# A change to a kernel

A Trainium2 kernel in raw Bass. Each change is traced through the code before it is run; then its result is given, and at the end why.

## The inputs

From the reference program:

~~~python
D_MODEL = 1024
BATCH = 1
SEQ = 512
DEPTH = 1
D_MIX = D_MODEL
EPS = 1e-6
GLA_HEADS = 4
GLA_DK = D_MODEL // 32
GLA_DV = D_MODEL // 16
GLA_QK = GLA_HEADS * GLA_DK
GLA_W = GLA_HEADS * GLA_DV
GLA_RANK = 16
GLA_TAU = 16.0
GLA_CHUNK = 64
FNET_GROUPS = 4
FNET_DG = D_MODEL // 16
FNET_W = FNET_GROUPS * FNET_DG
MLA_HEADS = 8
MLA_NOPE = D_MODEL // 16
MLA_ROPE = D_MODEL // 32
MLA_V = D_MODEL // 16
MLA_Q_RANK = D_MODEL // 4
MLA_KV_RANK = D_MODEL // 8
MLA_W = MLA_HEADS * MLA_V
ROPE_THETA = 10000.0
Q_BLOCK = 128
IN_SPLITS = (GLA_QK, GLA_QK, GLA_W, GLA_W, GLA_RANK, GLA_RANK, FNET_W, MLA_Q_RANK, MLA_KV_RANK, MLA_ROPE)
IN_WIDTH = GLA_QK * 2 + GLA_W * 2 + GLA_RANK * 2 + FNET_W + MLA_Q_RANK + MLA_KV_RANK + MLA_ROPE
N_GROUPS = 4
EXPERTS_PER_GROUP = 8
N_EXPERTS = N_GROUPS * EXPERTS_PER_GROUP
TOP_K = 2
D_EXPERT = D_MODEL // 4
kernel_name = "hybrid_gla_fnet_mla_hmoe_encoder"
~~~

The reference program's inputs, by name, type and shape:

~~~text
x: float32 [1, 512, 1024]
positions: int32 [1, 512]
norm1_g: float32 [1, 1024]
w_in: float32 [1, 1024, 1472]
gla_wa_f: float32 [1, 16, 128]
gla_ba_f: float32 [1, 128]
gla_wa_b: float32 [1, 16, 128]
gla_ba_b: float32 [1, 128]
gla_norm_g: float32 [1, 64]
fnet_w: float32 [1, 4, 64, 64]
mla_q_norm_g: float32 [1, 256]
mla_w_uq: float32 [1, 256, 768]
mla_kv_norm_g: float32 [1, 128]
mla_w_ukv: float32 [1, 128, 1024]
w_out: float32 [1, 1024, 1024]
norm2_g: float32 [1, 1024]
moe_w_rg: float32 [1, 1024, 4]
moe_b_rg: float32 [1, 4]
moe_w_re: float32 [1, 1024, 32]
moe_b_re: float32 [1, 32]
moe_w_gate: float32 [1, 32, 1024, 256]
moe_w_up: float32 [1, 32, 1024, 256]
moe_w_down: float32 [1, 32, 256, 1024]
final_norm_g: float32 [1024]
~~~

## The kernel

This version passes the check below. Parts that the changes do not touch are left out, as marked.

~~~python
from contextlib import ExitStack
import numpy as np
import concourse.bass as bass
from concourse import mybir
F32 = mybir.dt.float32
I32 = mybir.dt.int32
ALU = mybir.AluOpType
ACT = mybir.ActivationFunctionType
AX = mybir.AxisListType.X
P = 128
D = 1024
S = 512
T = S // P
C = D // P
EPS = 1e-6
GQ, GK, GV, GG, GA, FU, CQ, CKV, KR, W_IN = 0, 128, 256, 512, 768, 800, 1056, 1312, 1440, 1472
GH, GDK, GDV, TAU, CHUNK = 4, 32, 64, 16.0, 64
NCH = S // CHUNK
FREQ = S // 2 + 1
MH, NOPE, ROPE, MV = 8, 64, 32, 64
QD = NOPE + ROPE
HALF = ROPE // 2
NG, EPG, NE, DE = 4, 8, 32, 256
BLOCK = 64
RING = 4
FIRST = RING + 3
PAIRS = NE // 2
EARLY, MIX_TURN = 3, 8
OVB = S // BLOCK
STACK, ONE_UP, SMALL = 65, 65 + NG + NE, 65 + NG + NE + BLOCK
# ... lines 31 to 38 left out
        before = frees[bank]
# ... lines 40 to 130 left out
def attention_item(i):
    pair, half, tile, u = i // 8, i // 4 % 2, i // 2 % 2, i % 2
    return 2 * half + tile, 2 * pair + u, i // 4 % 2, tile, u
def shape_constants():
# ... lines 135 to 146 left out
    tri = np.stack([j < i, np.ones((P, P), bool)], axis=1)
    small = np.zeros((P, SMALL))
# ... lines 149 to 161 left out
def encoder_kernel(nc, d, out):
    ctx = ExitStack()
    with ctx:
        def sb(name, shape, dt=F32):
            return ctx.enter_context(nc.sbuf_tensor(name, shape, dt))
        def sem(name):
            return ctx.enter_context(nc.semaphore(name))
        PLAN, FILLS, FREES = psum_plan()
        x_v = d["x"].rearrange("b (t p) n -> p (b t) n", p=P)
        out_v = out.rearrange("b (t p) n -> p (b t) n", p=P)
# ... lines 172 to 178 left out
        y_d = nc.dram_tensor("y_scratch", (2 * S, D), F32, kind="Internal").ap()
        y_rows = y_d.rearrange("t (h n) -> (t h) n", h=2)
        X = sb("X", [P, T, D])
        MIX = sb("MIX", [P, T, D])
        XT = sb("XT", [P, C * S])
        WO = sb("WO", [P, C * D])
        EW = sb("EW", [P, RING, 3, C * DE])
        G = sb("G", [P, 5632])
        ident = sb("ident", [P, P])
        mask = sb("mask", [P, 2, P], I32)
        tri = sb("tri", [P, 2, P])
        small = sb("small", [P, SMALL])
        pos1 = sb("pos1", [P, T, NE])
        rank = sb("rank", [P, NE])
        wr = sb("wr", [P, C, 64])
# ... lines 194 to 199 stand in the diff
        ba = sb("ba", [P, 2])
        stat = sb("stat", [P, 64])
        ropet = sb("ropet", [P, 2, T, HALF])
        wts = sb("wts", [P, T, 2])
# ... lines 204 to 269 left out
        nm = sb("nm", [P, T * MH])
        rs = sb("rs", [P, T * MH])
        ri = sb("ri", [P, T * MH])
# ... lines 273 to 277 left out
        sqj = view(G, 3584, (D,))
# ... lines 279 to 281 left out
        sel4 = view(G, 3584, (T, 4, BLOCK))
        sel0 = view(G, 2560, (T, 2, BLOCK))
        Y = view(G, 2560, (2, 512))
        hs = view(G, 3584, (2, P))
        hg = view(G, 3840, (2, P))
        hT = view(G, 4096, (2, 2, BLOCK))
# ... lines 288 to 293 stand in the diff
                                                      X[:, 0:2, :].rearrange("p t n -> p (t n)")]
# ... lines 295 to 297 left out
        oh = view(G, 2176, (T, 2, NE))
        lst = G[0:NE, 2048:2304]
        lv = view(G, 4352, (3, NE))
# ... lines 301 to 305 left out
        ypair = view(ywide, 0, (T, 2, D))
        banks = [ctx.enter_context(nc.psum_tensor(f"bank{b}", [P, 512], F32)) for b in range(8)]
# ... lines 308 to 314 left out
        mla_w_landed = sem("mla_w_landed")
# ... lines 316 to 322 stand in the diff
        pool_chain = sem("pool_chain")
        angles_ready = sem("angles_ready")
        tables_ready = sem("tables_ready")
        squares_ready = sem("squares_ready")
# ... lines 327 to 349 left out
        x3_ready = sem("x3_ready")
        ov_tmp = sem("ov_tmp")
        held_done = sem("held_done")
        SQ2, SQ3 = T + 2 * T + GH, 3 * T + 2 * T + GH
# ... lines 354 to 362 left out
        scattered = sem("scattered")
# ... lines 364 to 369 stand in the diff
        row_ready = sem("row_ready")
# ... lines 371 to 374 left out
        gu_landed = [sem(f"gu_landed{s}") for s in range(FIRST)]
        dn_landed = [sem(f"dn_landed{s}") for s in range(FIRST)]
        xe_full = sem("xe_full")
        xe_ready = sem("xe_ready")
        gu_full = sem("gu_full")
# ... lines 380 to 383 left out
        y_full = sem("y_full")
        y_ready = sem("y_ready")
        y_stored = [sem(f"y_stored{s}") for s in range(2)]
# ... lines 387 to 398 left out
        ov_y = sem("ov_y")
# ... lines 400 to 405 stand in the diff
        out_ready = sem("out_ready")
        out_stored = sem("out_stored")
        def open_bank(key):
# ... lines 409 to 411 left out
            return banks[b]
        def close_bank(ins, key):
            ins.then_inc(bank_full[PLAN[key][0]], 1)
        def filled(eng, key):
            b, full, _, _ = PLAN[key]
            eng.wait_ge(bank_full[b], full)
            return banks[b]
        def free_bank(ins, key):
            ins.then_inc(bank_free[PLAN[key][0]], 1)
# ... lines 421 to 426 stand in the diff
                count[0] += 1
# ... lines 428 to 434 stand in the diff
            sp.dma_start(small[:, :], d["c_small"]).then_inc(first_landed, 16)
# ... lines 436 to 438 left out
            sp.dma_start(ident[:, :], d["c_ident"]).then_inc(first_landed, 16)
            sp.dma_start(gain1[:, :], d["norm1_g"][0].rearrange("(p c) -> p c", c=C)).then_inc(first_landed, 16)
            for t in range(T):
                sp.dma_start(X[:, t, :], x_v[:, t, :]).then_inc(x_landed[t], 16)
# ... lines 443 to 449 left out
            for dst, src in ((ba[:, 0:1], d["gla_ba_f"].rearrange("l n -> n l")),
                             (ba[:, 1:2], d["gla_ba_b"].rearrange("l n -> n l")),
                             (gainq[:, :], d["mla_q_norm_g"][0].rearrange("(p c) -> p c", c=2)),
# ... lines 453 to 458 stand in the diff
                             (wr[:, :, 0:NG], d["moe_w_rg"][0].rearrange("(p c) n -> p c n", c=C)),
                             (wr[:, :, NG:NG + NE], d["moe_w_re"][0].rearrange("(p c) n -> p c n", c=C)),
                             (rbias[:, 0:NG], d["moe_b_rg"][0].partition_broadcast(P)),
                             (rbias[:, NG:], d["moe_b_re"][0].partition_broadcast(P))):
# ... lines 463 to 467 left out
            sp.wait_ge(fill_ready, 1)
# ... lines 469 to 474 stand in the diff
                sp.dma_start(fw[r, g // 2, r], d["fnet_w"][0, g]).then_inc(fnet_landed, 16)
# ... lines 476 to 481 left out
            sp.dma_start(g2b, d["norm2_g"][0].partition_broadcast(P)).then_inc(g2_landed, 16)
            sp.dma_start(w_out_sb[:, 0:C // 2], w_out_v[:, 0:C // 2]).then_inc(wout_landed, 16)
            sp.dma_start(w_out_sb[:, C // 2:], w_out_v[:, C // 2:]).then_inc(wout_landed, 16)
            def load_gate_up(place, e):
                one = isinstance(e, int)
                for w, src in enumerate((w_gate_v, w_up_v)):
                    sp.dma_start(gu_at[place][:, w * C * DE:(w + 1) * C * DE],
                                 src[e] if one else src[e].rearrange("e p n -> p (e n)")).then_inc(gu_landed[place], 16)
            def load_down(place, e):
                one = isinstance(e, int)
                sp.dma_start(dn_at[place].rearrange("p (c n) -> p c n", c=2),
                             w_down_v[e] if one else w_down_v[e].rearrange("e p c n -> p (e c) n")).then_inc(dn_landed[place], 16)
            for h in range(MH):
                drained(sp, ("qT", h))
            load_gate_up(2, 2)
            load_down(2, 2)
# ... lines 498 to 503 stand in the diff
            load_gate_up(3, 3)
            for s in (0, 1):
                load_gate_up(s, s)
                load_down(s, s)
            for t in range(T):
                if t == T - 1:
# ... lines 510 to 512 left out
                    load_gate_up(RING + 1, RING + 1)
# ... lines 514 to 516 left out
                sp.dma_start(x2_d[t * P:(t + 1) * P, :], X[:, t, :]).then_inc(x2_stored, 16)
            for t in range(T):
                drained(sp, ("Lf", t))
            load_gate_up(RING + 2, RING + 2)
            sp.wait_ge(pick_done, 1)
            sp.wait_ge(x2_stored, 16 * T)
            load_down(RING + 2, RING + 2)
            sp.wait_ge(nmax_ready, 1)
            load_down(RING + 1, RING + 1)
            sp.wait_ge(gu_full, 1)
            load_gate_up(0, FIRST)
            sp.wait_ge(gu_full, 2)
# ... lines 529 to 549 stand in the diff
                            sp.wait_ge(held_done, e * (OVB * 3) + k * 3 + 1)
                            sp.dma_start(ovl[q * BLOCK:(q + 1) * BLOCK, 0:2],
                                         list_d[bass.ds(e * S + k * BLOCK, BLOCK), :]).then_inc(ov_list, 16)
                        for w, src in enumerate((w_gate_v, w_up_v)):
                            sp.wait_ge(ov_y, e * OVB + k + 1)
# ... lines 555 to 568 stand in the diff
            for t in range(T):
                pe.wait_ge(x_landed[t], 16)
                for c in range(C):
                    if t == 0:
                        open_bank(("xT", c))
                    mm = pe.transpose(banks[PLAN[("xT", c)][0]][:, t * P:(t + 1) * P], X[:, t, c:D:C], ident[:, :])
# ... lines 575 to 640 left out
            for dd in range(2):
                drained(pe, ("kendT", dd))
                for odd in range(2):
                    ps = open_bank(("kv", dd, odd))
                    rows = slice(CHUNK * odd, CHUNK * odd + CHUNK)
# ... lines 646 to 660 left out
            def within_chunks(dd):
                for h in range(GH):
                    open_bank(("att", dd, h))
                for t in range(T):
                    at = slice(t * P, (t + 1) * P)
                    for h in range(GH):
                        rows = slice(GDK * h, GDK * (h + 1))
# ... lines 668 to 734 left out
            for dd in range(2):
                for n in range(1, NCH) if dd == 0 else range(NCH - 1):
                    t, u = n // 2, n % 2
                    for h in range(GH):
                        rows = slice(GDK * h, GDK * (h + 1))
# ... lines 740 to 746 left out
            for kind, i in attention_order():
# ... lines 748 to 765 left out
                else:
                    hp, half = i // 2, i % 2
# ... lines 768 to 784 left out
            for step in OUT_ORDER:
# ... lines 786 to 802 left out
                elif kind == "Lf":
# ... lines 804 to 806 left out
                    for c in range(C):
                        half = slice(64 * (c % 2), 64 * (c % 2) + 64)
# ... lines 809 to 839 left out
            for pair in (1, 2):
# ... lines 841 to 845 left out
                if pair == 1:
                    pe.wait_ge(picked, 2)
                    for half in range(2):
                        tokens(0, half).then_inc(xe_full, 1)
# ... lines 850 to 864 left out
            def down(place, par):
                bank = banks[4 + par]
                wv = dn_at[place].rearrange("p (c n) -> p c n", c=2)
                for m in range(2):
                    for q in range(2):
                        mm = pe.matmul(bank[BLOCK * q:BLOCK * (q + 1), :], hT[:, par, m, :],
                                       wv[:, m, q * 512:(q + 1) * 512], start=(m == 0), stop=(m == 1))
                return mm
            def next_tokens(pair, half):
                pe.wait_ge(xg_scaled, pair)
                pe.wait_ge(xe_ready, 2 * pair - 1 + half)
# ... lines 876 to 881 stand in the diff
                    pe.wait_ge(hg_ready, e - 1)
                gate_up(place, par, e // 2 % 2).then_inc(gu_full, 1)
                if e == 1:
                    pe.wait_ge(list_loaded, 32)
                    ps = open_bank("listT")
                    pe.transpose(ps[:, 0:NE], lst[:, 0::2], ident[0:NE, 0:NE])
                    close_bank(pe.transpose(ps[:, NE:2 * NE], lst[:, 1::2], ident[0:NE, 0:NE]), "listT")
                    drained(pe, "count")
                    last_down(0)
                    for half in range(2):
# ... lines 892 to 898 stand in the diff
                    drained(pe, ("ids", e + 1))
                else:
                    pe.wait_ge(hT_ready, e - 1)
# ... lines 902 to 907 stand in the diff
                pe.wait_ge(hT_ready, e + 1)
                if e >= 2:
                    pe.wait_ge(y_ready, e - 1)
                down(place, e % 2).then_inc(y_full, 1)
            def place_of(e):
                return e % FIRST, e // FIRST + 1
# ... lines 914 to 916 left out
            for e in range(NE):
# ... lines 918 to 925 stand in the diff
                    for c in range(C):
                        mm = pe.transpose(banks[c // 4][:, c % 4 * P:(c % 4 + 1) * P], ovx[:, c:D:C], ident[:, :])
# ... lines 928 to 930 left out
                    gate_up(0, 0, 0).then_inc(ov_gu, 1)
                    pe.wait_ge(ov_hg, n + 1)
# ... lines 933 to 938 stand in the diff
            norms = [0]
            def root_guess(dst, src):
# ... lines 941 to 945 left out
            def square_x(t):
                act.wait_ge(x_landed[t], 16)
                act.activation(junk, X[:, t, :], ACT.Square, accum_out=stat[:, t:t + 1]).then_inc(squares_ready, 1)
                act.wait_ge(squares_ready, t + 1)
# ... lines 950 to 962 left out
            def copy_ckr(t):
# ... lines 964 to 966 left out
                act.activation(squares_out[:, 0:128], ckr[:, t, 0:128], ACT.Square, accum_out=stat[:, 20 + t:21 + t]).then_inc(squares_ready, 1)
                act.wait_ge(squares_ready, T + 2 * t + 1)
                drained(act, ("ucq", t))
                act.activation(squares_out, ucq[:, t, 256:512], ACT.Square, accum_out=stat[:, 16 + t:17 + t]).then_inc(squares_ready, 1)
                act.wait_ge(squares_ready, T + 2 * t + 2)
# ... lines 972 to 1024 left out
            def exponent(i):
# ... lines 1026 to 1029 left out
                free_bank(act.activation(probs[:, i % 4], ps[:, :], ACT.Exp, bias=nm[:, i:i + 1],
                                         accum_out=rs[:, i:i + 1]), ("S", i))
# ... lines 1032 to 1052 left out
            for step in OUT_ORDER:
                kind, t = step[0:2]
                if kind == "out":
                    n = step[2]
                    drained(act, step)
                    act.activation(sqh, X[:, t, n * 512:(n + 1) * 512], ACT.Square,
                                   scale=float(D) ** -0.5, accum_out=rn2[:, t, 4 * n:4 * n + 1]).then_inc(squares_ready, 1)
                    act.wait_ge(squares_ready, SQ2 + 2 * t + n + 1)
# ... lines 1061 to 1074 left out
                elif kind == "pos":
                    act.wait_ge(logit_ready, 2 * t + 1)
                    act.activation(rt[:, t, 1, 0:NG], lg[:, t, 0:NG], ACT.Exp, bias=rt[:, t, 0, 3:4],
                                   accum_out=rt[:, t, 0, 0:1]).then_inc(rexp_ready, 1)
# ... lines 1079 to 1083 left out
            act.activation(xg[0][:, 512:D], banks[1][:, :], ACT.Copy).then_inc(picked, 1)
# ... lines 1085 to 1088 left out
            def expert(e):
                act.wait_ge(gu_full, e + 1)
                if e >= 2:
                    act.wait_ge(hg_ready, e - 1)
                act.activation(hs[:, e % 2], banks[2 + e % 2][:, 0:P], ACT.Silu).then_inc(silu_done, 1)
            def copy_tokens(pair, half):
                act.wait_ge(xe_full, 2 * pair + half + 1)
                act.activation(xeT[:, pair % 2, 4 * half:4 * half + 4],
                               banks[half][:, :].rearrange("p (j s) -> p j s", j=4), ACT.Copy).then_inc(xe_ready, 1)
# ... lines 1098 to 1103 stand in the diff
                                      list_d.rearrange("(e s) o -> e (s o)", e=NE)[:, 0:2 * BLOCK]).then_inc(list_loaded, 16)
                if e == 1:
                    copy_tokens(1, 0)
# ... lines 1107 to 1115 stand in the diff
                        act.activation(xeT[:, 0, 4 * half:4 * half + 4],
                                       banks[half][:, :].rearrange("p (j s) -> p j s", j=4), ACT.Copy).then_inc(ov_xc, 1)
                    act.wait_ge(ov_gu, n + 1)
# ... lines 1119 to 1127 stand in the diff
            link = linker(dve, dve_chain)
            norms = [0]
            def variance(dst, ss, n):
                dve.tensor_scalar(dst, ss, 1.0 / n, EPS, ALU.mult, ALU.add).then_inc(var_ready, 1)
                norms[0] += 1
            def refine(guess, var, tmp, count=None):
# ... lines 1134 to 1136 left out
                link(dve.scalar_tensor_tensor(guess, tmp, 1.5, guess, ALU.add, ALU.mult))
            dve.wait_ge(first_landed, 64)
            dve.tensor_copy(lrow[:, :, :, 0], small[:, 41:49].rearrange("p (t r) -> p t r", t=T)).then_inc(row_ready, 1)
# ... lines 1140 to 1150 left out
            dve.tensor_scalar(kk, kk, float(np.pi / 2), None, ALU.add).then_inc(angles_ready, 1)
# ... lines 1152 to 1154 left out
            dve.wait_ge(squares_ready, T)
# ... lines 1156 to 1174 left out
            dve.wait_ge(consts_landed, 16 * N_CONSTS)
# ... lines 1176 to 1318 left out
            for step in OUT_ORDER:
# ... lines 1320 to 1339 left out
                elif kind == "L":
# ... lines 1341 to 1345 left out
                    dve.tensor_reduce(sc[:, 3:4], lg[:, t, 0:NG], AX, ALU.max, negate=True).then_inc(logit_ready, 1)
# ... lines 1347 to 1354 left out
                    dve.tensor_tensor(mska[:, t], oh[:, t, 0], oh[:, t, 1], ALU.add).then_inc(picks_ready, 1)
                    dve.tensor_tensor(sc[:, 5:6], sc[:, 7:8], sc[:, 6:7], ALU.subtract).then_inc(logit_ready, 1)
                elif kind == "pos":
                    ps = filled(dve, step)
                    link(dve.scalar_tensor_tensor(pos1[:, t], ps[:, 0:NE], 1.0, mska[:, t], ALU.add, ALU.mult))
                    for e in range(2):
                        dve.tensor_scalar(sel0[:, t, e], small[:, ONE_UP:], pos1[:, t, e:e + 1], rn2[:, t, 2:3],
                                          ALU.is_equal, ALU.mult).then_inc(sel_ready, 1)
                    dve.tensor_tensor(sel4[:, t], pos1[:, t, 2:6].unsqueeze(2).to_broadcast([P, 4, BLOCK]),
                                      small[:, ONE_UP:].unsqueeze(1).to_broadcast([P, 4, BLOCK]),
                                      ALU.is_equal).then_inc(sel4_ready, 1)
# ... lines 1366 to 1375 left out
            dve.tensor_copy(xg[0][:, 0:512], banks[0][:, :]).then_inc(picked, 1)
            for pair in (1, 2):
                ps = filled(dve, ("ids", pair))
                link(dve.tensor_scalar(rgla[:, 0, pair:pair + 1], ps[:, 0:1], 0.0, EMPTY, ALU.is_equal, ALU.mult))
                dve.scalar_tensor_tensor(gidx[:, pair:pair + 1], ps[:, 0:1], -1.0, rgla[:, 0, pair:pair + 1],
                                         ALU.add, ALU.add).then_inc(early_idx, 1)
                free_bank(dve.tensor_copy(rslot[:, pair:pair + 1], ps[:, 1:2]), ("ids", pair))
                if pair == 1:
                    dve.wait_ge(xe_full, 1)
# ... lines 1385 to 1393 stand in the diff
                if e >= 2:
                    dve.wait_ge(hT_full, e - 1)
                dve.tensor_tensor(hg[:, e % 2], hs[:, e % 2], banks[2 + e % 2][:, P:2 * P], ALU.mult).then_inc(hg_ready, 1)
            def copy_h(e):
                dve.wait_ge(hT_full, e + 1)
                if e >= 2:
                    dve.wait_ge(y_full, e - 1)
                dve.tensor_copy(hT[:, e % 2].rearrange("p m s -> p (m s)"), banks[6 + e % 2][:, 0:P]).then_inc(hT_ready, 1)
            def copy_y(e):
                dve.wait_ge(y_full, e + 1)
                if e >= 2:
                    dve.wait_ge(y_stored[e % 2], e // 2 * 16)
                dve.tensor_copy(Y[:, e % 2], banks[4 + e % 2][:, :]).then_inc(y_ready, 1)
# ... lines 1407 to 1414 left out
            def read_list():
                ps = filled(dve, "listT")
                link(dve.tensor_copy(lv[:, 2], ps[:, 0:NE]))
                dve.tensor_scalar(sidx[:, :], lv[:, 2], 2.0, small[:, 40:41], ALU.mult, ALU.add).then_inc(idx_ready, 1)
                link(dve.tensor_scalar(lv[:, 0], lv[:, 2], float(S + 1), -float(S), ALU.is_ge, ALU.mult))
                for q in range(2):
                    rows = slice(q * BLOCK, (q + 1) * BLOCK)
                    dve.scalar_tensor_tensor(gidx[rows, 3:PAIRS], lv[rows, 2, 6 + q:NE:2], -1.0, lv[rows, 0, 6 + q:NE:2],
                                             ALU.add, ALU.add).then_inc(idx_ready, 1)
# ... lines 1424 to 1436 stand in the diff
                    scale_tokens((e + 3) // 2)
            copy_y(NE - 1)
            dve.wait_ge(nmax_ready, 1)
            with dve.If(dve.value_load(nmax[0:1, 0:1]) > BLOCK):
                with dve.Fori(0, NE * OVB) as n:
                    dve.wait_ge(ov_list, n * 32 + 32)
                    dve.tensor_scalar(ovl[:, 2:3], ovl[:, 0:1], float(S + 1), -float(S), ALU.is_ge, ALU.mult).then_inc(ov_tmp, 1)
                    dve.tensor_scalar(ov_s[:, :], ovl[:, 0:1], 2.0, small[:, 40:41], ALU.mult, ALU.add).then_inc(ov_idx, 1)
                    dve.wait_ge(ov_tmp, n + 1)
                    dve.scalar_tensor_tensor(ov_g[:, :], ovl[:, 0:1], -1.0, ovl[:, 2:3], ALU.add, ALU.add).then_inc(ov_idx, 1)
# ... lines 1447 to 1449 left out
                    dve.tensor_tensor(hg[:, 0], hs[:, 0], banks[2][:, P:2 * P], ALU.mult).then_inc(ov_hg, 1)
                    dve.wait_ge(ov_hT, n + 1)
                    dve.tensor_copy(hT[:, 0].rearrange("p m s -> p (m s)"), banks[6][:, 0:P]).then_inc(ov_hc, 1)
                    dve.wait_ge(ov_y, n + 2)
                    dve.tensor_copy(Y[:, 0], banks[4][:, :]).then_inc(ov_yc, 1)
            def mean_square(t):
                dve.wait_ge(squares_ready, SQ3 + t + 1)
                variance(stat[:, 52 + t:53 + t], stat[:, 48 + t:49 + t], D)
                dve.wait_ge(var_ready, norms[0])
            def root(t):
                dve.wait_ge(guess_ready, norms[0])
                guess, tmp = stat[:, 56 + t:57 + t], stat[:, 60 + t:61 + t]
                link(dve.tensor_tensor(tmp, guess, guess, ALU.mult))
                link(dve.scalar_tensor_tensor(tmp, tmp, -0.5, stat[:, 52 + t:53 + t], ALU.mult, ALU.mult))
                dve.scalar_tensor_tensor(guess, tmp, 1.5, guess, ALU.add, ALU.mult).then_inc(root_ready, 1)
            def finish(t):
# ... lines 1466 to 1487 stand in the diff
            def hold():
                pool.tensor_tensor(held[:, 0:1], held[:, 1:2], held[:, 1:2], ALU.add).then_inc(held_done, 1)
# ... lines 1490 to 1494 left out
            pool.memset(keep.rearrange("p (n s) -> p n s", s=CHUNK)[:, :, 0:1], 0.0).then_inc(keep_ready, 1)
# ... lines 1496 to 1501 stand in the diff
            pool.memset(att.rearrange("p t h n -> p (t h n)"), 0.0).then_inc(att_zero, 1)
            def rotate(x1, x2, o1, o2, sin, cos, t1, t2, t3, t4):
# ... lines 1504 to 1508 left out
                return pool.tensor_tensor(o2, t3, t4, ALU.add)
            pool.wait_ge(consts_landed, 16 * N_CONSTS)
# ... lines 1511 to 1531 left out
            pool.tensor_tensor(MIX[:, :, 0:256], MIX[:, :, 0:256], vg[:, :, 256:512], ALU.mult).then_inc(gla_out, 1)
# ... lines 1533 to 1540 left out
            def scatter(e):
                pool.wait_ge(y_ready, e + 1)
                pool.indirect_dma_start(y_rows, bass.IndirectOffsetOnAxis(ap=sidx[:, e:e + 1], axis=0),
                                        Y[:, e % 2], None,
                                        bounds_check=4 * S - 1, oob_is_err=False).then_inc(y_stored[e % 2], 16)
# ... lines 1546 to 1550 left out
            pool.wait_ge(x2_stored, 16 * T)
            for pair in (1, 2):
# ... lines 1553 to 1566 stand in the diff
                    hold()
                    pool.indirect_dma_start(ovx, None, x2_d,
# ... lines 1569 to 1571 left out
                    pool.wait_ge(ov_yc, n + 1)
                    hold()
                    pool.indirect_dma_start(y_rows, bass.IndirectOffsetOnAxis(ap=ov_s[:, 0:1], axis=0),
                                            Y[:, 0], None,
                                            bounds_check=4 * S - 1, oob_is_err=False).then_inc(ov_stored, 16)
                    pool.wait_ge(held_done, n * 3 + 3)
# ... lines 1578 to 1584 stand in the diff
def kernel(**inputs):
# ... lines 1586 to 1599 left out
~~~

## The check

Each version is built for the chip and then run in the instruction-level simulator with its race detector on. The run must end, and the outputs must be finite and agree with the reference within bounds. A version can fail by a data race, a semaphore race, a deadlock, NaN or inf, wrong values, a read of memory that it has not written, or a refusal by the build. The simulator fills memory that was never written with NaN and refuses most reads of bytes that still belong to an earlier tile.

## Change 1, to the kernel above

~~~diff
--- before.py
+++ after.py
@@ -194,6 +194,7 @@
         rbias = sb("rbias", [P, NG + NE])
         gain1 = sb("gain1", [P, C])
         gain2 = sb("gain2", [P, C])
+        gainf = sb("gainf", [P, C])
         gainq = sb("gainq", [P, 2])
         gainkv = sb("gainkv", [P, 1])
         gain_gla = sb("gain_gla", [P, GDV])
@@ -288,6 +289,14 @@
         gfb = view(XT, 0, (D,))
         xg = [X[:, 2, :], X[:, 3, :]]
         ovx = MIX[:, 0, :]
+        yzero = MIX[:, 3, 512:D]
+        onehot_held = [MIX[:, i, 0:512].rearrange("p (t d s) -> p t d s", t=T, d=2) for i in range(2)]
+        gf_spread = [MIX[:, i, 512:D].rearrange("p (k c) -> p k c", c=C) for i in (0, 3)]
+        diag_w1 = MIX[:, 1, 512:D].rearrange("p (t n) -> p t n", t=T)
+        diag_w0 = MIX[:, 2, 512:512 + P]
+        slots_held = [MIX[:, 2, 0:512], MIX[:, 3, 0:512]]
+        w_held = ri[:, 0:2 * T].rearrange("p (t e) -> p t e", e=2)
+        tail_sq = ri[:, 2 * T:2 * T + 1]
         gu_at = [EW[:, s, 0:2].rearrange("p w n -> p (w n)") for s in range(RING)]
         gu_at += [MIX[:, :, :].rearrange("p t n -> p (t n)"), WO[:, 0:2 * C * DE], XT[:, 0:2 * C * DE]]
         dn_at = [EW[:, s, 2] for s in range(RING)] + [WO[:, 2 * C * DE:3 * C * DE], G[:, 0:C * DE],
@@ -316,7 +325,8 @@
         dft_landed = sem("dft_landed")
         fnet_landed = sem("fnet_landed")
         wout_landed = sem("wout_landed")
-        gf_landed = sem("gf_landed")
+        gf_full = sem("gf_full")
+        gf_copied = sem("gf_copied")
         krope_copied = sem("krope_copied")
         dve_chain = sem("dve_chain")
         act_chain = sem("act_chain")
@@ -364,6 +374,7 @@
         list_loaded = sem("list_loaded")
         idx_ready = sem("idx_ready")
         nmax_ready = sem("nmax_ready")
+        weights_ready = sem("weights_ready")
         xg_landed = [sem(f"xg_landed{s}") for s in range(2)]
         sel_ready = sem("sel_ready")
         sel4_ready = sem("sel4_ready")
@@ -400,6 +411,15 @@
         ov_yc = sem("ov_yc")
         ov_stored = sem("ov_stored")
         moe_done = sem("moe_done")
+        zero_ready = sem("zero_ready")
+        y_zeroed = sem("y_zeroed")
+        onehot_ready = sem("onehot_ready")
+        diag_ready = sem("diag_ready")
+        spread_ready = sem("spread_ready")
+        slots_full = sem("slots_full")
+        slots_ready = sem("slots_ready")
+        first_added = sem("first_added")
+        sum_full = sem("sum_full")
         pair_landed = [[sem(f"pair_landed{t}_{r}") for r in range(2)] for t in range(T)]
         x_back = [sem(f"x_back{t}") for t in range(T)]
         root_ready = sem("root_ready")
@@ -421,6 +441,8 @@
         def drained(eng, key):
             b, _, _, after = PLAN[key]
             eng.wait_ge(bank_free[b], after)
+        def sum_bank(t):
+            return ((2, 6), (4, 3), (5, 7), (0, 1))[t]
         def linker(eng, chain):
             count = [0]
             def link(ins):
@@ -428,7 +450,7 @@
                 ins.then_inc(chain, 1)
                 eng.wait_ge(chain, count[0])
             return link
-        N_CONSTS = 13
+        N_CONSTS = 14
         block = ctx.enter_context(nc.Block())
         @block.sync
         def _(sp):
@@ -453,6 +475,7 @@
                              (gainkv[:, :], d["mla_kv_norm_g"].rearrange("l n -> n l")),
                              (gain_gla[:, :], d["gla_norm_g"][0].partition_broadcast(P)),
                              (gain2[:, :], d["norm2_g"][0].rearrange("(p c) -> p c", c=C)),
+                             (gainf[:, :], d["final_norm_g"].rearrange("(p c) -> p c", c=C)),
                              (mask[:, :, :], d["c_mask"]),
                              (tri[:, :, :], d["c_tri"]),
                              (rank[:, :], d["c_rank"]),
@@ -469,6 +492,10 @@
             for i in range(2):
                 sp.dma_start(list_d.rearrange("(p n) o -> p (n o)", p=P)[:, i * P:(i + 1) * P],
                              lfill[:, :]).then_inc(list_filled, 16)
+            sp.wait_ge(zero_ready, 1)
+            for b in range(2 * T):
+                sp.dma_start(y_d[b * P:(b + 1) * P, :].rearrange("p (h n) -> p h n", h=2),
+                             yzero.unsqueeze(1).to_broadcast([P, 2, 512])).then_inc(y_zeroed, 16)
             sp.wait_ge(fnetw_zero, 1)
             for g in range(4):
                 r = slice(64 * (g % 2), 64 * (g % 2) + 64)
@@ -498,6 +525,7 @@
             load_down(3, 3)
             for c in range(4):
                 drained(sp, ("mT", c))
+            sp.wait_ge(y_zeroed, 16 * 2 * T)
             load_gate_up(RING, RING)
             for t in range(T):
                 drained(sp, ("O", t))
@@ -529,21 +557,24 @@
             load_gate_up(1, FIRST + 1)
             sp.wait_ge(y_full, 1)
             load_down(0, FIRST)
-            for e in range(FIRST + 2, NE):
+            for e in range(FIRST + 2, NE - 1):
                 sp.wait_ge(gu_full, e - FIRST + 1)
                 load_gate_up(e % FIRST, e)
                 sp.wait_ge(y_full, e - FIRST)
                 load_down((e - 1) % FIRST, e - 1)
+            sp.wait_ge(y_full, NE - FIRST - 1)
+            load_down((NE - 2) % FIRST, NE - 2)
+            sp.wait_ge(gu_full, NE - FIRST)
+            load_gate_up((NE - 1) % FIRST, NE - 1)
             sp.wait_ge(y_full, NE - FIRST)
             load_down((NE - 1) % FIRST, NE - 1)
             sp.wait_ge(xe_full, NE)
             sp.wait_ge(y_full, NE - RING)
-            for t in range(T):
+            for t in (T - 1, 0, 1, 2):
                 sp.dma_start(X[:, t, :], x2_d[t * P:(t + 1) * P, :]).then_inc(x_back[t], 16)
-            sp.dma_start(gfb, d["final_norm_g"].partition_broadcast(P)).then_inc(gf_landed, 16)
             sp.wait_ge(nmax_ready, 1)
-            sp.wait_ge(y_full, NE)
             with sp.If(sp.value_load(nmax[0:1, 0:1]) > BLOCK):
+                sp.wait_ge(y_full, NE)
                 with sp.Fori(0, NE) as e:
                     with sp.Fori(0, OVB) as k:
                         for q in range(2):
@@ -555,14 +586,20 @@
                             sp.dma_start(EW[:, 0, w], src[bass.ds(e, 1)].rearrange("e p n -> p (e n)")).then_inc(ov_w, 16)
                         sp.dma_start(EW[:, 0, 2].rearrange("p (c n) -> p c n", c=2),
                                      w_down_v[bass.ds(e, 1)].rearrange("e p c n -> p (e c) n")).then_inc(ov_w, 16)
-            sp.wait_ge(moe_done, 1)
+                sp.wait_ge(moe_done, 1)
+            for q in range(2):
+                sp.wait_ge(y_stored[q], 16 * (NE // 2 - 1))
             for t in range(T):
                 for r in range(2):
                     sp.dma_start(ypair[:, t, r], y_d[r * S + t * P:r * S + (t + 1) * P, :]).then_inc(pair_landed[t][r], 16)
-            for t in range(T):
+            for t in range(T - 1):
                 sp.wait_ge(out_ready, t + 1)
                 sp.dma_start(out_v[:, t, :], X[:, t, :]).then_inc(out_stored, 16)
-            sp.wait_ge(out_stored, 16 * T)
+            for n in range(2):
+                sp.wait_ge(out_ready, T + n)
+                cols = slice(n * 512, (n + 1) * 512)
+                sp.dma_start(out_v[:, T - 1, cols], X[:, T - 1, cols]).then_inc(out_stored, 16)
+            sp.wait_ge(out_stored, 16 * (T + 1))
         @block.tensor
         def _(pe):
             pe.wait_ge(first_landed, 64)
@@ -876,6 +913,18 @@
                 tokens(pair, half).then_inc(xe_full, 1)
             def expert(e):
                 par, (place, loads) = e % 2, place_of(e)
+                if e == NE - 1:
+                    pe.wait_ge(slots_ready, 2)
+                    pe.wait_ge(spread_ready, 2)
+                    for n in range(2):
+                        mm = pe.matmul(banks[n][:, :], tri[:, 1, :], gf_spread[n].rearrange("p k c -> p (k c)"),
+                                       start=True, stop=True)
+                    mm.then_inc(gf_full, 1)
+                    last_down(e - 1)
+                    pe.wait_ge(y_ready, e)
+                    pe.wait_ge(gf_copied, 1)
+                    held_rows(T - 1, 0, True)
+                    held_rows(0, 0, True)
                 pe.wait_ge(gu_landed[place], loads * 32)
                 pe.wait_ge(xe_ready, e + 2 - par)
                 if e >= 2:
@@ -892,7 +941,14 @@
                         next_tokens(1, half)
                 if 2 <= e < NE - 2:
                     next_tokens(e // 2 + 1, par)
-                if e >= 2:
+                if e == NE - 2:
+                    pe.wait_ge(onehot_ready, 2 * T)
+                    for i in range(2):
+                        for t in range(T):
+                            mm = pe.transpose(banks[i][:, t * P:(t + 1) * P],
+                                              onehot_held[i][:, t].rearrange("p d s -> p (d s)"), ident[:, :])
+                        mm.then_inc(slots_full, 1)
+                if 2 <= e < NE - 1:
                     last_down(e - 1)
                 pe.wait_ge(hg_ready, e + 1)
                 if e < 2:
@@ -902,6 +958,13 @@
                 if e == 1:
                     drained(pe, "listT")
                 transpose_h(par).then_inc(hT_full, 1)
+                if e == NE - 1:
+                    held_rows(1, 0, True)
+            def held_rows(t, i, start):
+                for n in range(2):
+                    rows = slice(BLOCK * n, BLOCK * (n + 1))
+                    pe.matmul(banks[sum_bank(t)[n]][:, :], slots_held[i][rows, t * P:(t + 1) * P], Y[rows, i],
+                              start=start, stop=False)
             def last_down(e):
                 place, loads = place_of(e)
                 pe.wait_ge(dn_landed[place], loads * 16)
@@ -918,8 +981,8 @@
                 expert(e)
             last_down(NE - 1)
             pe.wait_ge(nmax_ready, 1)
-            pe.wait_ge(y_ready, NE)
             with pe.If(pe.value_load(nmax[0:1, 0:1]) > BLOCK):
+                pe.wait_ge(y_ready, NE)
                 pe.nop().then_inc(ov_y, 1)
                 with pe.Fori(0, NE * OVB) as n:
                     pe.wait_ge(ov_sc, n + 1)
@@ -933,6 +996,35 @@
                     transpose_h(0).then_inc(ov_hT, 1)
                     pe.wait_ge(ov_hc, n + 1)
                     down(0, 0).then_inc(ov_y, 1)
+                pe.wait_ge(ov_yc, NE * OVB)
+                for t in (T - 1, 0, 1):
+                    held_rows(t, 0, True)
+            def last_x():
+                pe.wait_ge(x_back[T - 1], 16)
+                for n in range(2):
+                    pe.matmul(banks[sum_bank(T - 1)[n]][:, :], ident[:, :], X[:, T - 1, n * 512:(n + 1) * 512],
+                              start=False, stop=False)
+            def rank_rows(t, r, weight, n, last=True):
+                pe.wait_ge(pair_landed[t][r], 16)
+                return pe.matmul(banks[sum_bank(t)[n]][:, :], weight, ypair[:, t, r, n * 512:(n + 1) * 512],
+                                 start=False, stop=last)
+            def second_rows(t):
+                rank_rows(t, 1, diag_w1[:, t], 0)
+                rank_rows(t, 1, diag_w1[:, t], 1).then_inc(sum_full, 1)
+            last_x()
+            pe.wait_ge(diag_ready, T + 1)
+            pe.wait_ge(y_ready, NE)
+            held_rows(0, 1, False)
+            held_rows(1, 1, False)
+            second_rows(0)
+            held_rows(2, 0, True)
+            held_rows(2, 1, False)
+            second_rows(1)
+            held_rows(T - 1, 1, False)
+            second_rows(2)
+            for n in range(2):
+                rank_rows(T - 1, 0, diag_w0, n, last=False)
+                rank_rows(T - 1, 1, diag_w1[:, T - 1], n).then_inc(sum_full, 1)
         @block.scalar
         def _(act):
             link = linker(act, act_chain)
@@ -1098,6 +1190,7 @@
             for e in range(NE):
                 expert(e)
                 if e == 0:
+                    act.wait_ge(weights_ready, 1)
                     act.wait_ge(scattered, 16 * 2 * T)
                     for i in range(2):
                         act.dma_start(lst[:, i * P:(i + 1) * P],
@@ -1107,9 +1200,16 @@
                     copy_tokens(1, 1)
                 if 2 <= e < NE - 2:
                     copy_tokens(e // 2 + 1, e % 2)
+                if e == NE - 2:
+                    for i in range(2):
+                        act.wait_ge(slots_full, i + 1)
+                        act.activation(slots_held[i], banks[i][:, :], ACT.Copy).then_inc(slots_ready, 1)
+                    act.wait_ge(gf_full, 1)
+                    act.activation(gfb[:, 0:512], banks[0][:, :], ACT.Copy)
+                    act.activation(gfb[:, 512:D], banks[1][:, :], ACT.Copy).then_inc(gf_copied, 1)
             act.wait_ge(nmax_ready, 1)
-            act.wait_ge(y_ready, NE)
             with act.If(act.value_load(nmax[0:1, 0:1]) > BLOCK):
+                act.wait_ge(y_ready, NE)
                 with act.Fori(0, NE * OVB) as n:
                     act.wait_ge(ov_xt, n + 1)
                     for half in range(2):
@@ -1119,9 +1219,16 @@
                     act.activation(hs[:, 0], banks[2][:, 0:P], ACT.Silu).then_inc(ov_silu, 1)
             act.preload_act_table_set("natural_log_exp_and_others")
             for t in range(T):
-                act.wait_ge(x3_ready, t + 1)
-                act.activation(sqj, X[:, t, :], ACT.Square, accum_out=stat[:, 48 + t:49 + t]).then_inc(squares_ready, 1)
-                act.wait_ge(squares_ready, SQ3 + t + 1)
+                if t < T - 1:
+                    act.wait_ge(x3_ready, 2 * t + 2)
+                    act.activation(sqj, X[:, t, :], ACT.Square, accum_out=stat[:, 48 + t:49 + t]).then_inc(squares_ready, 1)
+                    act.wait_ge(squares_ready, SQ3 + t + 1)
+                else:
+                    for n in range(2):
+                        act.wait_ge(sum_full, T + n)
+                        act.activation(sqj[:, 0:512], banks[sum_bank(t)[n]][:, :], ACT.Square,
+                                       accum_out=stat[:, 48 + t:49 + t] if n == 0 else tail_sq).then_inc(squares_ready, 1)
+                        act.wait_ge(squares_ready, SQ3 + t + n + 1)
                 root_guess(stat[:, 56 + t:57 + t], stat[:, 52 + t:53 + t])
         @block.vector
         def _(dve):
@@ -1385,9 +1492,16 @@
                     dve.tensor_tensor(xeT[:, 0, 0:4], banks[0][:, :].rearrange("p (j s) -> p j s", j=4),
                                       gain2[:, 0:4].unsqueeze(2).to_broadcast([P, 4, P]), ALU.mult).then_inc(xe_ready, 1)
             weights(T - 1)
+            held_w = nm[:, 0:4 * T].rearrange("p (t e r) -> p t e r", e=2, r=2)
+            dve.tensor_tensor(held_w, oh[:, :, :, NE - 2:NE].rearrange("p t r e -> p t e r"),
+                              wts[:, :, :].unsqueeze(2).to_broadcast([P, T, 2, 2]), ALU.mult).then_inc(weights_ready, 1)
+            dve.wait_ge(weights_ready, 1)
+            link(dve.tensor_reduce(w_held, held_w, AX, ALU.add))
             ps = filled(dve, "count")
             free_bank(dve.tensor_reduce(lv[:, 0, 0:1], ps[:, 0:NE], AX, ALU.max), "count")
             drained(dve, "count")
+            link(dve.tensor_scalar(rs[:, 0:1], lv[:, 0, 0:1], float(BLOCK), None, ALU.is_le))
+            link(dve.tensor_scalar(w_held, w_held, rs[:, 0:1], None, ALU.mult))
             dve.tensor_copy(nmax[:, :], lv[:, 0, 0:1]).then_inc(nmax_ready, 1)
             def gated(e):
                 dve.wait_ge(silu_done, e + 1)
@@ -1424,13 +1538,32 @@
                 link(dve.tensor_copy(rslot[0:BLOCK, 3:PAIRS], ps[0:BLOCK, NE + 6:2 * NE:2]))
                 free_bank(dve.tensor_copy(rslot[BLOCK:P, 3:PAIRS], ps[BLOCK:P, NE + 7:2 * NE:2]), "listT")
                 drained(dve, "listT")
+            def held_slots(i):
+                for t in range(T):
+                    dve.tensor_scalar(onehot_held[i][:, t], small[:, ONE_UP:].unsqueeze(1).to_broadcast([P, 2, BLOCK]),
+                                      pos1[:, t, NE - 2 + i:NE - 1 + i], w_held[:, t, i:i + 1],
+                                      ALU.is_equal, ALU.mult).then_inc(onehot_ready, 1)
+            def diagonals():
+                for t in range(T):
+                    dve.tensor_scalar(diag_w1[:, t], ident[:, :], wts[:, t, 1:2], None, ALU.mult).then_inc(diag_ready, 1)
+                dve.tensor_scalar(diag_w0, ident[:, :], wts[:, T - 1, 0:1], None, ALU.mult).then_inc(diag_ready, 1)
+            def spread_gain(n):
+                dve.tensor_tensor(gf_spread[n], ident[:, n * 64:(n + 1) * 64].unsqueeze(2).to_broadcast([P, 64, C]),
+                                  gainf[:, :].unsqueeze(1).to_broadcast([P, 64, C]), ALU.mult).then_inc(spread_ready, 1)
             for e in range(NE):
                 if e == 1:
                     read_list()
+                if e == NE - 1:
+                    copy_y(e - 1)
                 gated(e)
-                if e >= 1:
+                if 1 <= e < NE - 1:
                     copy_y(e - 1)
                 copy_h(e)
+                if NE - 6 <= e < NE - 4:
+                    held_slots(e - (NE - 6))
+                    spread_gain(e - (NE - 6))
+                if e == NE - 4:
+                    diagonals()
                 if e == 0:
                     scale_tokens(1)
                 elif e % 2 == 1 and (e + 3) // 2 < PAIRS:
@@ -1466,22 +1599,44 @@
                 dve.wait_ge(root_ready, t + 1)
                 dve.scalar_tensor_tensor(X[:, t, :], X[:, t, :], stat[:, 56 + t:57 + t], gfb,
                                          ALU.mult, ALU.mult).then_inc(out_ready, 1)
-            dve.wait_ge(gf_landed, 16)
-            for t in range(T):
+            def add_first(t):
                 dve.wait_ge(x_back[t], 16)
                 dve.wait_ge(pair_landed[t][0], 16)
-                link(dve.scalar_tensor_tensor(X[:, t, :], ypair[:, t, 0], wts[:, t, 0:1], X[:, t, :], ALU.mult, ALU.add))
-                if t >= 1:
-                    mean_square(t - 1)
-                dve.wait_ge(pair_landed[t][1], 16)
-                dve.scalar_tensor_tensor(X[:, t, :], ypair[:, t, 1], wts[:, t, 1:2], X[:, t, :],
-                                         ALU.mult, ALU.add).then_inc(x3_ready, 1)
-                if t >= 1:
-                    root(t - 1)
-                    finish(t - 1)
+                dve.scalar_tensor_tensor(X[:, t, :], ypair[:, t, 0], wts[:, t, 0:1], X[:, t, :],
+                                         ALU.mult, ALU.add).then_inc(first_added, 1)
+            def add_sum(t, n):
+                dve.wait_ge(first_added, t + 1)
+                dve.wait_ge(sum_full, t + 1)
+                half = X[:, t, n * 512:(n + 1) * 512]
+                dve.tensor_tensor(half, banks[sum_bank(t)[n]][:, :], half, ALU.add).then_inc(x3_ready, 1)
+            add_first(0)
+            add_first(1)
+            add_sum(0, 0)
+            add_sum(0, 1)
+            add_first(2)
+            add_sum(1, 0)
+            mean_square(0)
+            add_sum(1, 1)
+            dve.wait_ge(gf_copied, 1)
+            root(0)
+            finish(0)
+            add_sum(2, 0)
+            mean_square(1)
+            add_sum(2, 1)
+            root(1)
+            finish(1)
+            mean_square(2)
+            root(2)
+            finish(2)
+            dve.wait_ge(squares_ready, SQ3 + T + 1)
+            link(dve.tensor_tensor(stat[:, 48 + T - 1:48 + T], stat[:, 48 + T - 1:48 + T], tail_sq, ALU.add))
             mean_square(T - 1)
             root(T - 1)
-            finish(T - 1)
+            dve.wait_ge(root_ready, T)
+            for n in range(2):
+                cols = slice(n * 512, (n + 1) * 512)
+                dve.scalar_tensor_tensor(X[:, T - 1, cols], banks[sum_bank(T - 1)[n]][:, :], stat[:, 56 + T - 1:56 + T],
+                                         gfb[:, cols], ALU.mult, ALU.mult).then_inc(out_ready, 1)
         @block.gpsimd
         def _(pool):
             link = linker(pool, pool_chain)
@@ -1496,6 +1651,8 @@
             link(pool.memset(krp[:, :, 0:NOPE], 0.0))
             link(pool.memset(lfill[:, :], 0.0))
             pool.memset(lfill[:, 0::2], EMPTY).then_inc(fill_ready, 1)
+            pool.wait_ge(squares_ready, T)
+            pool.memset(yzero, 0.0).then_inc(zero_ready, 1)
             for t in range(T):
                 drained(pool, ("vg", t))
             pool.memset(fw, 0.0).then_inc(fnetw_zero, 1)
@@ -1553,14 +1710,15 @@
                 pool.wait_ge(early_idx, pair)
                 gather(pair)
             pool.wait_ge(idx_ready, 3)
-            for e in range(NE):
+            pool.wait_ge(y_zeroed, 16 * 2 * T)
+            for e in range(NE - 2):
                 scatter(e)
                 if e % 2 == 0 and e // 2 + 3 < PAIRS:
                     gather(e // 2 + 3)
-            for q in range(2):
-                pool.wait_ge(y_stored[q], 16 * NE // 2)
             pool.wait_ge(nmax_ready, 1)
             with pool.If(pool.value_load(nmax[0:1, 0:1]) > BLOCK):
+                for q in range(2):
+                    pool.wait_ge(y_stored[q], 16 * (NE // 2 - 1))
                 with pool.Fori(0, NE * OVB) as n:
                     pool.wait_ge(held_done, n * 3 + 1)
                     pool.wait_ge(ov_idx, n * 2 + 2)
@@ -1578,7 +1736,7 @@
                     pool.wait_ge(ov_stored, n * 16 + 16)
                     hold()
                 pool.wait_ge(held_done, NE * OVB * 3 + 1)
-            pool.nop().then_inc(moe_done, 1)
+                pool.nop().then_inc(moe_done, 1)
 _INS = ["x", "positions", "norm1_g", "w_in", "gla_wa_f", "gla_ba_f", "gla_wa_b", "gla_ba_b", "gla_norm_g", "fnet_w",
         "mla_q_norm_g", "mla_w_uq", "mla_kv_norm_g", "mla_w_ukv", "w_out", "norm2_g", "moe_w_rg", "moe_b_rg",
         "moe_w_re", "moe_b_re", "moe_w_gate", "moe_w_up", "moe_w_down", "final_norm_g"]
~~~

### Trace

**Step 1. Hunks in order.**
- `gainf` [P,8] is added, and MIX and `ri` get new views.
- `gf_landed` goes and eleven new semaphores come. `sum_bank` maps t to banks (2,6), (4,3), (5,7), (0,1). `N_CONSTS` becomes 14.
- SP: `gainf` load, eight zero stores to `y_d`, a wait before `load_gate_up(RING, RING)`, the last weight loads reordered, X reload order 3,0,1,2, `moe_done` moved inside the If, new `y_stored` waits, and the last output tile split.
- PE: gain matmuls, slot transposes, `held_rows`, and sums in PSUM.
- ACT: a `weights_ready` wait, slot and gain copies, and a split last square.
- DVE: held weights, one-hots, diagonals, gain spread, and a new tail.
- Pool: `yzero` memset, a `y_zeroed` wait, scatters for 30 experts only, and `moe_done` in the If.

**Step 2. Constants.** One entry joins the list and `N_CONSTS` grows by one. `gainf` holds final_norm_g[8p+c]. The gain matmul multiplies `tri[:, 1, :]`, all ones, by ident[p,64n+k]·gainf[p,c]. Column 8k+c of bank n is therefore gain[512n+8k+c] in every partition, which is the old broadcast.

**Step 3. Zero stores.** Can a zero land after a real row? Pool has `pool.wait_ge(y_zeroed, 16 * 2 * T)` before `scatter(0)`, and eight stores give 128. They cover 8·128 = 1024 rows. SP waits for `zero_ready`, which needs `squares_ready` T. Those squares need X loads that SP issued earlier, so no visible cycle. `load_gate_up(RING, RING)`, which overwrites MIX, follows SP's own `y_zeroed` wait. Does another engine write MIX[:,3,512:] while the stores read it? Printed lines show GLA output in columns 0:256, and only four `mT` transposes precede the MIX load. The remaining MIX uses and `junk` are left out, so no fault can be shown.

**Step 4. Last weight loads.** The loop now ends at e=30, which loads gate/up 30 and down 29. Down 30 goes to place 2, last used by 23, so `y_full` 24 = NE-FIRST-1 suffices. Gate/up 31 goes to place 3, last used by 24, and `gu_full` 25 suffices. Down 31 waits for 25. The counts agree.

**Step 5. New MIX views against place 4.** Place 4 serves e = 4, 11, 18, 25. DVE writes `onehot_held[0]` at e=26, after `gated(26)`, hence after `gu_full` 27, so gate/up 25 has been read. The views are disjoint: one-hots in tiles 0 and 1 low, slots in tiles 2 and 3 low, spreads in tiles 0 and 3 high, diag_w1 in tile 1 high, diag_w0 in tile 2 at 512:640. `gfb` lies in XT, place 6, last expert 27; ACT writes it after `gu_full` 31.

**Step 6. Held weights.** `oh` occupies G 2176:2432 and `lst` G 2048:2304, so the list load could overwrite `oh`. `act.wait_ge(weights_ready, 1)` closes that. In `held_w`, [P,4,2,2], the r axis is last and is reduced. All three patterns have at most three free dims, which fits the 3-D patterns the Trainium skill gives for a two-tensor op, with the partition carried separately. `nm`, `rs` and `ri` belong to finished attention. The product reads `wts` right after `weights(T - 1)`. Whether that helper waits for its last write is in lines left out.

**Step 7. PE at e=30.** Are banks 0 and 1 free for the slot transposes? The expert waited for `xe_ready` 32, the last token copy. `onehot_ready` reaches 8 at DVE's e=27. ACT copies each bank after `slots_full` 1 and 2. PE reuses the banks only after `slots_ready` 2 and `spread_ready` 2.

**Step 8. PE at e=31, deadlock question.** `gf_full` lets ACT, still in its e=30 body, raise `gf_copied`. `last_down(30)` needs `hT_ready` 31, given by DVE's e=30 body. `y_ready` 31 needs `copy_y(30)`, which DVE now does before `gated(31)`. It needs `y_stored[0]` 240, and scatters 0,2,…,28 give 15·16. Nothing there needs gate/up 31, so the cycle does not form.

**Step 9. Banks of the early sums.** Tile 3 takes banks 0,1 after `gf_copied`. Tile 0 takes bank 2, read by silu and `gated(30)`, and bank 6, read by `copy_h(30)`; both precede `hT_ready` 31. Tile 1 takes bank 4, freed by `y_ready` 31, and bank 3, whose readers finished by `hg_ready` 32. Tile 2 takes banks 5 and 7 after `y_ready` 32 and `hT_ready` 32. Expert 31 itself uses 3, 7 and 5, so no live data is cleared. The two row halves of `held_rows` go to different banks, which avoids the different-row-tile collision the Trainium skill's PSUM page warns of.

**Step 10. Sum values.** Rows 64n:64n+64 of `Y[:, i]` hold output columns of half n, and the transposed one-hot is duplicated in both row halves. The product is weight times expert row. Unscattered `y_d` rows hold zero. Could a padded slot give 0·NaN? List fill zeroes its odd words, so `rslot` is zero, and stale X data is finite; the row is finite.

**Step 11. SP tail.** `y_stored[q]` 240 covers experts 0 to 29, and no more scatters occur. `ypair` may be loaded while experts 30 and 31 run from EW slots 2 and 3. The definition of `ywide` is left out; 8192 floats fit in EW slots 0 and 1, dead by then. X tiles 0 and 1 wait for `y_full` 28, the last use of place 6. Tiles 2 and 3 wait for `xe_full` 32.

**Step 12. Tail counts.** `sum_full` goes 1,2,3 for tiles 0-2, then 4 and 5; ACT waits for `T + n` = 4,5. `x3_ready` rises twice per tile, and ACT waits for 2,4,6. Squares end at SQ3+5, matching `SQ3 + T + 1`. `mean_square(0)` needs x3 2, already given; ACT's next square needs 4, given by `add_sum(1, 1)`, before `root(0)`. `out_ready` ends at 5 and the stores total 5. DVE reads banks 0 and 1 only after ACT's squares and `root_ready` 4. `sqj` in G 3584:4608 avoids Y at 2560:3584, which PE may still read.

**Step 13. Overflow branch.** `w_held` is multiplied by zero when the maximum exceeds 64. Tiles 3, 0 and 1 restart with `start=True` after the final `ov_yc`, and tile 2 starts later. `moe_done` is raised and awaited under the same condition. PE still waits for `y_ready` NE on both paths.

**Step 14. Weighing.** No printed line yields a fault. The riskiest new access is PE restarting bank 3 for `held_rows(1, 0, True)` during expert 31, closed by `pe.wait_ge(hg_ready, e + 1)`. Residual risk is in unseen lines: MIX's high columns, `ywide`, and the end of `weights`. The forecast is a pass.

Verdict before the run: it passes the check (chance of passing: 77 in 100).

### Result

The version passed the check. It also gave the right result on a Trainium2 chip.

## Why change 1 passed

A near version failed with a data race:

~~~text
RaceCondition: Single-core race (core 0)
WRITE(G) without proper synchronization with prior op READ(G) which is DVE instruction #379, but this WRITE is only synchronized with DVE instructions through #372. The current op is SDMA packets on HWDGE queue of Activation (qActDynamicHW) engines 0,1,2,3,4,5,6,7,8,9,10,11,12,13,14,15 (#1 on engine 0).
Prior Instruction I-4304 : DVE TensorTensor wait:S[dve_chain]>=170 out=[dt.float32@nm_set:[[32, 128], [1, 16]]] in=[dt.float32@G_set+2206:[[5632, 128], [64, 4], [1, 2], [32, 2]], dt.float32@wts_set:[[8, 128], [2, 4], [0, 2], [1, 2]]] op=AluOpType.mult  update:S[dve_chain]++1
[cut]
~~~

From that version to this one:

~~~diff
--- before.py
+++ after.py
@@ -375,4 +375,5 @@
         idx_ready = sem("idx_ready")
         nmax_ready = sem("nmax_ready")
+        weights_ready = sem("weights_ready")
         xg_landed = [sem(f"xg_landed{s}") for s in range(2)]
         sel_ready = sem("sel_ready")
@@ -1190,4 +1191,5 @@
                 expert(e)
                 if e == 0:
+                    act.wait_ge(weights_ready, 1)
                     act.wait_ge(scattered, 16 * 2 * T)
                     for i in range(2):
@@ -1492,6 +1494,7 @@
             weights(T - 1)
             held_w = nm[:, 0:4 * T].rearrange("p (t e r) -> p t e r", e=2, r=2)
-            link(dve.tensor_tensor(held_w, oh[:, :, :, NE - 2:NE].rearrange("p t r e -> p t e r"),
-                                   wts[:, :, :].unsqueeze(2).to_broadcast([P, T, 2, 2]), ALU.mult))
+            dve.tensor_tensor(held_w, oh[:, :, :, NE - 2:NE].rearrange("p t r e -> p t e r"),
+                              wts[:, :, :].unsqueeze(2).to_broadcast([P, T, 2, 2]), ALU.mult).then_inc(weights_ready, 1)
+            dve.wait_ge(weights_ready, 1)
             link(dve.tensor_reduce(w_held, held_w, AX, ALU.add))
             ps = filled(dve, "count")
~~~

One place that breaks easily, as the near version shows, is the new late read of `oh`. `oh` is `view(G, 2176, (T, 2, NE))`, words 2176 to 2431. `lst` is `G[0:NE, 2048:2304]`, so the list load that ACT issues after `expert(0)` overwrites part of it. The change adds a product over `oh[:, :, :, NE - 2:NE]`, whose first word is 2176 + 30 = 2206.

The near version's message names this pair: the DVE TensorTensor reading `G_set+2206` and writing `nm_set`, and a write to G from Activation's HWDGE queue. That write was ordered only after DVE instructions through #372, while the read is #379. The product was then inside `link(...)`, which raises `dve_chain` and makes DVE wait. ACT did not wait for that increment. Its `act.wait_ge(scattered, 16 * 2 * T)` did not cover the read, as the message shows.

Here the product carries `.then_inc(weights_ready, 1)`, and ACT executes `act.wait_ge(weights_ready, 1)` before both `lst` loads. DVE's own `dve.wait_ge(weights_ready, 1)` keeps the order that `link` gave to the following reduce. The deciding rule comes from the message: an overwrite must be synchronized with the earlier read, and a chain that only the reader waits on does not do that for another queue.

The trace in hindsight. Step 6 decided it: it found the overlap of `oh` and `lst` and closed it with `act.wait_ge(weights_ready, 1)`, the very line that the near version lacks. Step 14 ranks the bank 3 restart as riskiest instead; the passing run raised no fault there, and no run printed here removes its wait.

Step 1 is false in "eleven new semaphores come": twelve are added, `gf_full`, `gf_copied`, `weights_ready` and the nine from `zero_ready` to `sum_full`.

Steps 3, 6 and 11 rested partly on left-out lines: the users of MIX's high columns, the end of `weights`, and `ywide`. Step 10's finite padded rows were partly a guess. The pass settles these for the inputs run. The overflow branch of step 13 is not shown to have run.

To carry over. When a change adds a later read of a buffer whose bytes a DMA on another engine's queue reuses, check that the engine that issues the DMA is synchronized with the reading engine's instructions through that new read, for example by a wait on an increment from it; a chain semaphore that only the reading engine waits on does not order the overwrite.
